# A change to a kernel

A Trainium2 kernel in Tile for eight cores. Each change is traced through the code before it is run; then its result is given, and at the end why.

## The inputs

From the reference program:

~~~python
D_MODEL = 2048
BATCH = 1
SEQ = 256
DEPTH = 2
GRID_W = 64
CTX_LEN = 256
N_MIXERS = 2
EPS = 1e-6
RWKV_HEAD = 64
RWKV_HEADS = D_MODEL // RWKV_HEAD
RWKV_LORA = max(32, int(round(1.8 * D_MODEL ** 0.5 / 32)) * 32)
RWKV_GN_EPS = 64e-5
N_SHIFT_TARGETS = 6
RET_HEADS = 8
RET_QK_HEAD = D_MODEL // RET_HEADS
RET_V_DIM = 2 * D_MODEL
RET_V_HEAD = RET_V_DIM // RET_HEADS
RET_IN_DIM = 2 * D_MODEL + 2 * RET_V_DIM
RET_CHUNK = 64
ROPE_BASE = 10000.0
N_RWKV_LAYERS = (DEPTH + N_MIXERS - 1) // N_MIXERS
N_RET_LAYERS = DEPTH // N_MIXERS
kernel_name = "hybrid_rwkv7_retention_dit_trunk"
F32 = jnp.float32
_first_inputs = setup_float32
~~~

The reference program's inputs, by name, type and shape, before any split over the cores:

~~~text
x: bfloat16 [1, 256, 2048]
c: bfloat16 [1, 2048]
ctx: bfloat16 [1, 256, 2048]
c_ctx: bfloat16 [2048]
ada_w: bfloat16 [2, 2048, 6144]
ada_b: bfloat16 [2, 6144]
norm_g: bfloat16 [2, 2048]
rk_mix: bfloat16 [1, 6, 2048]
rk_w_in: bfloat16 [1, 4, 2048, 2048]
rk_w0: bfloat16 [1, 2, 2048]
rk_w1: bfloat16 [1, 2, 2048, 96]
rk_w2: bfloat16 [1, 2, 96, 2048]
rk_a0: bfloat16 [1, 2, 2048]
rk_a1: bfloat16 [1, 2, 2048, 96]
rk_a2: bfloat16 [1, 2, 96, 2048]
rk_k_k: bfloat16 [1, 2048]
rk_k_a: bfloat16 [1, 2048]
rk_r_k: bfloat16 [1, 32, 64]
rk_ln_g: bfloat16 [1, 2048]
rk_ln_b: bfloat16 [1, 2048]
rk_w_out: bfloat16 [1, 2048, 2048]
rt_w_in: bfloat16 [1, 2048, 12288]
rt_decay_logit: bfloat16 [1, 2, 8]
rt_gn_g: bfloat16 [1, 4096]
rt_w_out: bfloat16 [1, 4096, 2048]
final_g: bfloat16 [2048]
~~~

## The kernel

This version passes the check below. Parts that the changes do not touch are left out, as marked.

~~~python
import contextlib
import math
import numpy as np
from concourse import mybir
import concourse.bass as bass
BF = mybir.dt.bfloat16
F16 = mybir.dt.float16
F32 = mybir.dt.float32
AF = mybir.ActivationFunctionType
OP = mybir.AluOpType
AX = mybir.AxisListType
P = 128
C8 = ("core_a", "core_b", "hbm")
GRP = [list(range(8))]
def input_shard_spec():
    return {
        "rk_w_in": (None, None, None, C8),
        "rk_w0": (None, None, C8),
        "rk_w2": (None, None, None, C8),
        "rk_a0": (None, None, C8),
        "rk_a2": (None, None, None, C8),
        "rk_k_k": (None, C8),
# ... lines 23 to 34 left out
    same = (s // 64) == (t // 64)
# ... lines 36 to 59 left out
def kernel(tc, ins, outs):
    nc = tc.nc
    V, S, PL, T = nc.vector, nc.scalar, nc.gpsimd, nc.tensor
    out = outs[0]
    early, late = _consts()
    CW = early.shape[1]
# ... lines 66 to 68 left out
    flip = [0]
    def evac(o, i):
        flip[0] ^= 1
        if flip[0]:
            V.tensor_copy(o, i)
        else:
            S.copy(o, i)
    def bcl(ap, n):
        return ap.unsqueeze(len(ap.shape)).to_broadcast(list(ap.shape) + [n])
    sb = tc.alloc_tile_pool(name="sb", bufs=1)
    pp = tc.alloc_tile_pool(name="pp", bufs=1, space=bass.MemoryType.PSUM)
    dp = sb
    def psA():
        return pp.tile([P, 512], F32, tag="pa", bufs=3, name="psa")
    def psB():
        return pp.tile([P, 512], F32, tag="pb", bufs=5, name="psb")
    def psBh(dt):
        return pp.tile([P, 1024], dt, tag="pb", bufs=5, name="psbh")
    def psX():
        return psB()
    def w4(shape, dt=BF):
        return sb.tile(shape, dt, tag="w4", bufs=8, name="w4")
    def q4(shape, dt):
        return sb.tile(shape, dt, tag="q4", bufs=6, name="q4")
    clk = [0.0]
    def mm_(out_, **k):
        clk[0] += 0.016 + 0.47e-3 * math.prod(out_.shape[1:])
        return tc.keep_in_program_order(T.matmul(out_, **k))
    def tp_(out_, *a):
        clk[0] += 0.016 + 0.47e-3 * math.prod(out_.shape[1:])
        return tc.keep_in_program_order(T.transpose(out_, *a))
    flags, held = {}, {}
    CAP = {"pre": 1, "st2": 1, "T": 2}
    def setf(f, lat=0.0):
        flags[f] = clk[0] + lat
    def unlock(l):
        held[l] -= 1
    def run(*gens):
        live = [[g_, 0.0, None] for g_ in gens]
        while live:
            pick, best = None, None
            for st in live:
                c_ = st[2]
                if c_ is None:
                    t_ = st[1]
                elif c_[0] == "w":
                    if c_[1] not in flags:
                        continue
                    t_ = max(st[1], flags[c_[1]])
                else:
                    if held.get(c_[1], 0) >= CAP[c_[1]]:
                        continue
                    t_ = st[1]
                if t_ <= clk[0]:
                    pick = st
                    break
                if best is None or t_ < best[0]:
                    best = (t_, st)
            if pick is None:
                assert best is not None, "streams are stuck"
                clk[0], pick = best
            if pick[2] is not None and pick[2][0] == "l":
                held[pick[2][1]] = held.get(pick[2][1], 0) + 1
            pick[2] = None
            r_ = next(pick[0], "end")
            if r_ == "end":
                live = [st for st in live if st is not pick]
            elif isinstance(r_, tuple):
                pick[2] = r_
            else:
                pick[1] = clk[0] + (r_ or 0.0)
    def ac_(*a, **k):
        return tc.keep_in_program_order(S.activation(*a, **k))
    def pl_tt(*a, **k):
        return tc.keep_in_program_order(PL.tensor_tensor(*a, **k))
    def pl_ts(*a, **k):
        return tc.keep_in_program_order(PL.tensor_scalar(*a, **k))
    idb = sb.tile([P, P], BF, name="idb")
    PL.memset(idb[:], 1.0)
    PL.affine_select(out=idb[:], in_=idb[:], pattern=[[1, P]], compare_op=OP.is_equal, fill=0.0, base=0, channel_multiplier=-1)
    idh = sb.tile([P, P], F16, name="idh")
    V.tensor_copy(idh[:], idb[:])
    ones = sb.tile([P, P], BF, name="ones")
    PL.memset(ones[:], 1.0)
    xt = []
    def load_x(i):
        t = w4([P, 2048])
        src = ins["ctx"][0] if i < 2 else ins["x"][0]
        nc.sync.dma_start(out=t[:], in_=src[(i % 2) * P : (i % 2 + 1) * P, :])
        xt.append(t)
    rowsA = sb.tile([P, P], BF, tag="rowsA", bufs=1, name="rowsA")
    rowsB = sb.tile([P, P], BF, name="rowsB")
# ... lines 161 to 166 left out
    lgr = sb.tile([P, 2], BF, name="lgr")
# ... lines 168 to 176 left out
    def load_ada(l, th):
        ws = []
        for h in range(2):
            w = w4([P, 8, 256])
            nc.sync.dma_start(
                out=w[:], in_=ins["ada_w"][l].rearrange("(k p) n -> p k n", p=P)[:, 8 * h : 8 * h + 8, bass.ds(pid * 256 + th * 2048, 256)]
            )
            ws.append(w)
        return ws
# ... lines 186 to 190 left out
    cst = sb.tile([P, CW], F16, name="cst")
    o = [0]
    def take(n):
        a = cst[:, o[0] : o[0] + n]
        o[0] += n
        return a
    LE, LT, GT, GE = take(P), take(P), take(P), take(P)
    CIND = take(2)
    MASKF, MASKR = take(P), take(P)
    LVL = [take(64) for _ in range(6)]
    I64 = take(64)
    CNT = take(6)
    eps = {}
    for v_ in (1e-6, 64e-5, 0.0):
        t_ = sb.tile([P, 1], F32, name=f"eps{len(eps)}")
        PL.memset(t_[:], v_)
        eps[v_] = t_
    def prsqrt(o_, t, mul, add):
        n_ = t.shape[0]
        S.activation(o_, t, AF.Sqrt, scale=mul, bias=eps[add][0:n_])
        V.reciprocal(o_, o_)
    lx = sb.tile([P, 2], F32, name="lx")
    lgs = sb.tile([P, 2], F32, name="lgs")
    lneg = sb.tile([P, 2], F32, name="lneg")
    l256 = sb.tile([P, 2], F32, name="l256")
    ldum = sb.tile([P, 1], F32, name="ldum")
# ... lines 217 to 223 left out
    colA = sb.tile([P, P], F32, name="colA")
    colB = sb.tile([P, P], F32, name="colB")
    def mkcol(rows, col):
        ps = psBh(BF)
        tp_(ps[:, 0:P], rows[:], idb[:])
        V.tensor_copy(col[:], ps[:, 0:P])
    mkcol(rowsA, colA)
    lora = sb.tile([97, 4, 2, 256], F16, tag="lora", bufs=1, name="lora")
    PL.memset(lora[96:97], 1.0)
    silc = sb.tile([P, 16, 2], F16, name="silc")
# ... lines 234 to 238 left out
    adao = sb.tile([P, 12, 2], F32, name="adao")
    ada0 = sb.tile([P, 8, 4, 2], F32, name="ada0")
    ada1 = sb.tile([P, 8, 8, 2], F32, name="ada1")
    def ada_mm(keys):
        for l, th in keys:
            w = adaw[l, th]
            ps = psB()
            for t2 in range(2):
                for kt in range(16):
                    mm_(ps[:, t2 * 2 : t2 * 2 + 2], lhsT=w[kt // 8][:, kt % 8, t2 * P : (t2 + 1) * P], rhs=silc[:, kt, :], start=(kt == 0), stop=(kt == 15))
            i0 = (l * 3 + th) * 2
            V.tensor_tensor(
                adao[:, i0 : i0 + 2, :], ps[:, 0:4].rearrange("p (t v) -> p t v", v=2), bcl(colB[:, 64 + i0 // 2 : 71 + i0 // 2 : 6], 2), op=OP.add
            )
    stack0 = contextlib.ExitStack()
    cc0 = stack0.enter_context(tc.collective(replica_groups=GRP, shared_outs=[ada0[:], lora[0:96], ada1[:]], sems=3))
    hT = sb.tile([P, 16, 512], F16, tag="hT", bufs=1, name="hT")
    ssq = sb.tile([P, 4], F32, name="ssq")
    dgs = sb.tile([P, 4, P], F16, tag="be", bufs=2, name="dgs")
    ssq2 = sb.tile([P, 4, 2], F32, name="ssq2")
    def xstat(n):
        jk = q4([P, 2048], F16)
        ac_(jk[:, 0:1024], xt[n][:, 0:1024], AF.Square, accum_out=ssq2[:, n, 0:1])
        jj = V.scalar_tensor_tensor(jk[:, 1024:2048], xt[n][:, 1024:2048], 1.0, xt[n][:, 1024:2048], op0=OP.mult, op1=OP.mult, accum_out=ssq2[:, n, 1:2])
        tc.keep_in_program_order(jj)
        V.tensor_tensor(ssq[:, n : n + 1], ssq2[:, n, 0:1], ssq2[:, n, 1:2], op=OP.add)
    def mk_gs(nm, g_col, shift, scale):
        G = sb.tile([P, 16, 2], F32, name="Gm" + nm)
        Sh = sb.tile([P, 16, 2], F32, name="Sh" + nm)
        pin = tc.keep_in_program_order if nm == "0" else (lambda i_: i_)
        pin(V.tensor_scalar(G[:].rearrange("p (r t) v -> p r t v", t=2), scale, 1.0, None, op0=OP.add))
        pin(V.tensor_tensor(G[:], G[:], bcl(g_col, 2), op=OP.mult))
        pin(V.tensor_copy(Sh[:].rearrange("p (r t) v -> p r t v", t=2), shift))
        return G, Sh
    def xdiag(n):
        ac_(ssq[:, n : n + 1], ssq[:, n : n + 1], AF.Sqrt, scale=1.0 / 2048, bias=eps[1e-6][:])
        V.reciprocal(ssq[:, n : n + 1], ssq[:, n : n + 1])
        V.tensor_scalar(dgs[:, n, :], idh[:], ssq[:, n : n + 1], None, op0=OP.mult)
    def xtrans(g, k2):
        ps = psB()
        for i in range(2):
            kt = k2 * 2 + i
            for n in range(2):
                mm_(ps[:, (i * 2 + n) * P : (i * 2 + n + 1) * P], lhsT=xt[g * 2 + n][:, kt * P : (kt + 1) * P], rhs=dgs[:, g * 2 + n, :], start=True, stop=True)
        evac(hT[:, 2 * k2 : 2 * k2 + 2, g * 256 : (g + 1) * 256], ps[:].rearrange("p (k t) -> p k t", k=2))
    def bcast0(sem, o_, i_, rep_):
        inc = cc0.remote_dma_broadcast_einops(o_, i_, remote_sem=cc0.sems[sem], repeat=rep_)
        return inc
    xstat(0)
# ... lines 288 to 299 left out
    def load_win(j, ws=None):
        win[j] = []
        for h in range(2):
            w = ws[h] if ws else w4([P, 8, 256])
            nc.sync.dma_start(out=w[:], in_=ins["rk_w_in"][0, j].rearrange("(k p) n -> p k n", p=P)[:, 8 * h : 8 * h + 8, :])
            win[j].append(w)
# ... lines 306 to 315 left out
    lt0 = sb.tile([P, 512], F16, name="lt0")
    nc.sync.dma_start(out=lt0[:], in_=cdram2[:, 0:512])
    bc = sb.tile([P, 5, 256], BF, name="bc")
    w2t = sb.tile([97, 4, 256], BF, tag="w2t", bufs=1, name="w2t")
    for i, (nm, bn_) in enumerate((("rk_w2", "rk_w0"), ("rk_a2", "rk_a0"))):
        nc.sync.dma_start(out=w2t[0:96, i * 2 : i * 2 + 2, :], in_=ins[nm][0].rearrange("d r n -> r d n"))
        nc.sync.dma_start(out=w2t[96:97, i * 2 : i * 2 + 2, :], in_=ins[bn_][0:1])
    for i, nm in enumerate(("rk_k_k", "rk_k_a", "rk_r_k", "rk_ln_g", "rk_ln_b")):
        src = ins[nm][:, :] if nm != "rk_r_k" else ins[nm].rearrange("o h n -> o (h n)")
        nc.sync.dma_start(out=bc[:, i, :], in_=src.to_broadcast([P, 256]))
# ... lines 326 to 331 left out
    for kt in range(16):
# ... lines 333 to 339 left out
    for k2 in range(8):
        ps = psB()
        for i in range(2):
            kt = k2 * 2 + i
# ... lines 344 to 354 left out
    dxT = sb.tile([P, 16, 512], F16, tag="dxT", bufs=1, name="dxT")
    SUB = OP.subtract
    def neg(k0, k1, sl):
        V.tensor_scalar(dxT[:, k0:k1, sl], hT[:, k0:k1, sl], -1.0, None, op0=OP.mult)
    def diff(k0, k1, dst0, src0, ln):
        e = pl_tt if dst0 < 256 and k0 in (4, 8) else V.tensor_tensor
        e(dxT[:, k0:k1, dst0 : dst0 + ln], hT[:, k0:k1, src0 : src0 + ln], hT[:, k0:k1, dst0 : dst0 + ln], op=SUB)
# ... lines 362 to 377 left out
    def mixcol(j, kt):
        return colA[:, 32 + j * 16 + kt : 33 + j * 16 + kt]
    def project(j, done, pool=(0, 1, 2, 3)):
        def mix(b4):
            t = q4([P, 4, 512], F16)
            for i in range(4):
                kt = b4 * 4 + i
                if i == 0 or (i == 3 and (b4 % 2 or b4 not in pool)):
                    V.tensor_scalar(t[:, i, :], dxT[:, kt, :], mixcol(j, kt), None, op0=OP.mult)
                elif i == 1 or b4 not in pool:
                    S.activation(t[:, i, :], dxT[:, kt, :], AF.Copy, scale=mixcol(j, kt))
                else:
                    pl_ts(t[:, i, :], dxT[:, kt, :], mixcol(j, kt), 0.0, op0=OP.mult, op1=OP.add)
            V.tensor_tensor(t[:], t[:], hT[:, b4 * 4 : b4 * 4 + 4, :], op=OP.add)
            return t
        nxt = mix(0)
        yield
        pa = [psA(), psA()]
        for b4 in range(4):
            xm, nxt = nxt, (mix(b4 + 1) if b4 < 3 else None)
            for i in range(4):
                kt = b4 * 4 + i
                for n in range(4):
                    mm_(pa[n // 2][:, (n % 2) * 256 : (n % 2) * 256 + 256], lhsT=xm[:, i, n * P : (n + 1) * P], rhs=win[j][kt // 8][:, kt % 8, :], start=(kt == 0 and n % 2 == 0), stop=(kt == 15 and n % 2 == 1))
                if kt == 15:
                    done(pa)
                yield
    def tok(dt, name, extra=(), **kw):
        return sb.tile([P, 4, *extra, 256], dt, name=name, **kw)
# ... lines 407 to 409 left out
    nrm = sb.tile([P, 16], F32, name="nrm")
    def done_k(pk):
        kkf = tok(F32, "kkf", tag="g4", bufs=2)
        sqs = sb.tile([P, 1024], F32, tag="g4", bufs=2, name="sqs")
# ... lines 414 to 422 left out
        for h in range(2):
            S.copy(k_t[:, 2 * h : 2 * h + 2, :], pk[h][:].rearrange("p (n c) -> p n c", n=2))
        V.reciprocal(nrm[:], nrm[:])
        V.tensor_tensor(kk[:].rearrange("p n (h c) -> p (n h) c", c=64), kkf[:].rearrange("p n (h c) -> p (n h) c", c=64), bcl(nrm[:], 64), op=OP.mult)
        V.tensor_scalar(nkk[:], kk[:], -0.5, None, op0=OP.mult)
    r_t = tok(F16, "r_t", tag="r_t", bufs=1)
    def done_r(pr):
        for h in range(2):
            evac(r_t[:, 2 * h : 2 * h + 2, :], pr[h][:].rearrange("p (n c) -> p n c", n=2))
    v_t = None
    def done_v(pv_):
        for h in range(2):
            vh = v_t[:, 2 * h : 2 * h + 2, :].rearrange("p n c -> p (n c)")
            S.copy(vh, pv_[h][:])
            vm = sb.tile([P, 8], F32, tag="bsum", bufs=2, name="vm")
            V.reduce_sum(vm[:], pv_[h][:].rearrange("p (g c) -> p g c", c=64), axis=AX.X)
            V.scalar_tensor_tensor(
                vc[:, 2 * h : 2 * h + 2, :].rearrange("p n (g c) -> p (n g) c", c=64), bcl(vm[:], 64), -1.0 / 64, pv_[h][:].rearrange("p (g c) -> p g c", c=64), op0=OP.mult, op1=OP.add
            )
    kds = tok(F16, "kds", tag="kds", bufs=1)
    def done_g(pg):
        for h in range(2):
            th = sb.tile([P, 512], F32, tag="ee", bufs=3, name="th")
            S.activation(th[:], pg[h][:], AF.Tanh, scale=0.5)
            V.scalar_tensor_tensor(lg_s[:, 2 * h : 2 * h + 2, :].rearrange("p n c -> p (n c)"), th[:], 1.0, pg[h][:], op0=OP.add, op1=OP.mult)
    def bonus(h):
        ns = slice(2 * h, 2 * h + 2)
        rr = ad_s[:, ns, :]
        pl_tt(rr, kds[:, ns, :], r_t[:, ns, :], op=OP.mult)
        pl_tt(rr, rr, bc[:, 2:3, :].to_broadcast([P, 2, 256]), op=OP.mult)
        bsum = sb.tile([P, 8], F32, tag="bsum", bufs=2, name="bsum")
        V.reduce_sum(bsum[:], rr.rearrange("p n (h c) -> p (n h) c", c=64), axis=AX.X)
        yield 4.0
        pl_tt(rr.rearrange("p n (h c) -> p (n h) c", c=64), v_t[:, ns, :].rearrange("p n (h c) -> p (n h) c", c=64), bcl(bsum[:], 64), op=OP.mult)
        pl_tt(rr, rr, bc[:, 4:5, :].to_broadcast([P, 2, 256]), op=OP.add)
    def gated(h):
        ns = slice(2 * h, 2 * h + 2)
        V.tensor_tensor(ad_s[:, ns, :], ad_s[:, ns, :], lg_s[:, ns, :], op=OP.mult)
        pl_tt(lg_s[:, ns, :], lg_s[:, ns, :], bc[:, 3:4, :].to_broadcast([P, 2, 256]), op=OP.mult)
    gk, gr = project(1, done_k, (3,)), project(0, done_r, ())
    next(gk)
    hm = sb.tile([P, 16, 2, 32], F16, tag="GM0", bufs=1, name="hm")
    dm = sb.tile([P, 16, 2, 32], F16, tag="GM1", bufs=1, name="dm")
    xls = []
    for g in range(2):
        S.copy(hm[:, :, g, :], hT[:, :, bass.ds(pid * 32 + g * 256, 32)])
        S.copy(dm[:, :, g, :], dxT[:, :, bass.ds(pid * 32 + g * 256, 32)])
    lo = sb.tile([96, 4, 64], F16, name="lo")
    psl = psB()
    for i in range(2):
        xl = sb.tile([P, 16, 64], F16, tag=f"GM{2 + i}", bufs=1, name="xl")
# ... lines 474 to 476 left out
    for _ in range(10):
# ... lines 478 to 497 left out
    for _ in gk:
# ... lines 499 to 501 left out
    hka = sb.tile([P, 256], F16, name="hka")
    omka = sb.tile([P, 256], F16, name="omka")
# ... lines 504 to 506 left out
    hc64 = sb.tile([P, 1], F32, name="hc64")
    PL.memset(hc64[:], -64.0 * hc)
    cbias = sb.tile([P, 2, 6], F32, name="cbias")
# ... lines 510 to 513 left out
    WC = sb.tile([P, 4, 4, 2], F32, name="WC")
    tA = [sb.tile([P, 4, 2, P], BF, name=f"tA{n}") for n in range(4)]
    GM = [sb.tile([P, 8, 2, P], BF, name=f"GM{n}") for n in range(4)]
    I64b = sb.tile([P, 64], BF, name="I64b")
    tc.keep_in_program_order(V.tensor_copy(I64b[:], I64))
    I8 = I64.unsqueeze(1).to_broadcast([P, 8, 64])
    NT = [GM[n][:, :, 0, 0:64] for n in range(4)]
    MK = [GM[n][:, :, 1, 0:64] for n in range(4)]
    RB = [GM[n][:, :, 0, 64:128] for n in range(4)]
    RK = [GM[n][:, :, 1, 64:128] for n in range(4)]
    TR, Xs = NT, MK
    ALS = {}
    def b2(ap):
        return ap.unsqueeze(1).to_broadcast([P, 2, 256])
    PRE = {}
    def pre(n):
        lsl = (n // 2, slice((n % 2) * P, (n % 2) * P + P))
        pw, pa_ = psB(), psB()
        for d in range(2):
            mm_(pw[:, d * 256 : d * 256 + 256], lhsT=lora[:, d, lsl[0], lsl[1]], rhs=w2t[:, d, :], start=True, stop=True)
        tw = sb.tile([P, 2, 256], F16, tag="tw", bufs=2, name="tw")
# ... lines 535 to 537 left out
        ta = sb.tile([P, 2, 256], F16, tag="a_", bufs=3, name="ta")
        S.activation(ta[:].rearrange("p d c -> p (d c)"), pa_[:], AF.Tanh, scale=0.5)
        yield 1.3
        bn = sb.tile([P, 2, 256], F16, tag="a_", bufs=3, name="bn")
        V.scalar_tensor_tensor(bn[:], ta[:], 1.0, b2(nkk[:, n, :]), op0=OP.add, op1=OP.mult)
        kd = sb.tile([P, 2, 256], F16, tag="a_", bufs=3, name="kd")
# ... lines 544 to 547 left out
        pss = []
        for i, (mf, mr) in enumerate(((LE, GE), (LT, GT), (GT, LT))):
            ps = psB()
            mm_(ps[:, 0:256], lhsT=mf, rhs=tw[:, 0, :], start=True, stop=True)
            mm_(ps[:, 256:512], lhsT=mr, rhs=tw[:, 1, :], start=True, stop=True)
            pss.append(ps)
        psw = psB()
        for d in range(2):
            for ct in range(2):
# ... lines 557 to 559 left out
        def ex(i, sg_, tg="eb", bufs=4):
            e = sb.tile([P, 2, 256], BF, tag=tg, bufs=bufs, name=tg)
            for d in range(2):
                S.activation(e[:, d, :], pss[i][:, d * 256 : d * 256 + 256], AF.Exp, scale=sg_ * hc, bias=cbias[:, (0 if sg_ > 0 else 1), 2 * i + d : 2 * i + d + 1])
            return e
        def tmp(nm):
            return sb.tile([P, 2, 256], BF, tag=nm, bufs=4 if nm == "al" else 2, name=nm)
        al, be, ka = tmp("al"), tmp("be"), tmp("ka")
# ... lines 568 to 579 left out
    def st2(n):
        epl, be, ka, tmp = PRE[n]
# ... lines 582 to 584 left out
        tB = sb.tile([P, 4, 2, P], BF, tag="tB", bufs=1, name="tB")
        for dst, pair in ((tB, (be, ka)), (tA[n], (al, ro))):
            ps = psBh(BF)
            for dc in range(4):
                for k3 in range(2):
                    tp_(ps[:, (dc * 2 + k3) * P : (dc * 2 + k3 + 1) * P], pair[k3][:, dc // 2, (dc % 2) * P : (dc % 2 + 1) * P], idb[:])
            S.copy(dst[:].rearrange("p a b t -> p (a b t)"), ps[:])
            yield 0.5
        for d in range(2):
# ... lines 594 to 597 left out
                    for hh in range(2):
                        for q in range(2):
                            mm_(
                                ps2[hh][q * 64 : q * 64 + 64, (ct * 2 + bk) * P : (ct * 2 + bk + 1) * P],
                                lhsT=tB[hh * 64 : hh * 64 + 64, d * 2 + ct, bk, q * 64 : q * 64 + 64],
                                rhs=tA[n][hh * 64 : hh * 64 + 64, d * 2 + ct, :, q * 64 : q * 64 + 64],
                                start=True,
                                stop=True,
                            )
            for hh in range(2):
                u0 = (d * 2 + hh) * 2
                V.tensor_tensor(
                    GM[n][:, u0 : u0 + 2].rearrange("p c b t -> p (c b) t"), ps2[hh][:, 0:512].rearrange("p (x t) -> p x t", t=P), mask, op=OP.mult
                )
            yield 0.2
    def umm(ps, lhs, rhs):
        for u in range(8):
            for q in range(2):
                qs = slice(q * 64, q * 64 + 64)
                mm_(ps[qs, u * 64 : u * 64 + 64], lhsT=lhs(u, qs), rhs=rhs(u, qs), start=True, stop=True)
    ORD = (0, 1, 3, 2)
    Tm, Tt = {}, {}
    def nlv(n, i, on_v=False):
        t = sb.tile([P, 8, 64], BF, tag="nl", bufs=4, name="nl")
        (V.tensor_tensor if on_v else pl_tt)(t[:], NT[n], LVL[i].unsqueeze(1).to_broadcast([P, 8, 64]), op=OP.mult)
        return t
    def newT(nm):
        return sb.tile([P, 8, 64], BF, tag=nm, bufs=3, name=nm)
    def v8(ps):
        return ps[:, 0:512].rearrange("p (u t) -> p u t", u=8)
    def tlev_a(n, i, nl):
        ps = psX()
        umm(ps, lambda u, qs: nl[qs, u, :], lambda u, qs: Tm[n][qs, u, :])
        Y = sb.tile([P, 8, 64], BF, tag="Y", bufs=4, name="Y")
        V.tensor_tensor(Y[:], v8(ps), I8, op=OP.add)
        return Y
    def tlev_b(n, i, Y):
        p2 = psX()
        umm(p2, lambda u, qs: Y[qs, u, :], lambda u, qs: Tt[n][qs, u, :])
        if i == 5:
            evac(TR[n], v8(p2))
            return
        p1 = psX()
        umm(p1, lambda u, qs: Tt[n][qs, u, :], lambda u, qs: Y[qs, u, :])
        a, b = newT("Tm"), newT("Tt")
        S.copy(b[:], v8(p2))
        S.copy(a[:], v8(p1))
        Tm[n], Tt[n] = a, b
    def csl(hh, ct):
        return slice(ct * P + hh * 64, ct * P + hh * 64 + 64)
    UQ = [(d, hh, ct, q) for d in range(2) for ct in range(2) for hh in range(2) for q in range(2)]
    def uix(d, hh, ct):
        return (d * 2 + hh) * 2 + ct
    def mm_hk(lhs, rhs):
        ps = [psB(), psB()]
        for d, hh, ct, q in UQ:
            qs = slice(q * 64, q * 64 + 64)
            po = ps[q][hh * 64 : hh * 64 + 64, (d * 2 + ct) * 64 : (d * 2 + ct) * 64 + 64]
            pairs = list(zip(lhs(d, hh, ct, qs), rhs(d, hh, ct, qs)))
            for i_, (l_, r_) in enumerate(pairs):
                mm_(po, lhsT=l_, rhs=r_, start=(i_ == 0), stop=(i_ == len(pairs) - 1))
        return [p_[:, 0:256].rearrange("p (a t) -> p a t", a=4) for p_ in ps]
    Ahs, DWs = {}, {}
    def st_ah(n):
        ps = psX()
        for d, hh, ct, q in UQ:
            qs = slice(q * 64, q * 64 + 64)
            u = uix(d, hh, ct)
            mm_(ps[qs, u * 64 : u * 64 + 64], lhsT=TR[n][qs, u, :], rhs=ALS[n][qs, d, csl(hh, ct)], start=True, stop=True)
        Ahs[n] = sb.tile([P, 8, 64], BF, tag="Y", bufs=4, name="Ah")
        evac(Ahs[n][:], v8(ps))
        DWs[n] = sb.tile([P, 4, 2, 64], F16, tag="nl", bufs=4, name="DW")
        V.tensor_tensor(DWs[n][:], I64.unsqueeze(1).unsqueeze(1).to_broadcast([P, 4, 2, 64]), bcl(WC[:, :, n, :], 64), op=OP.mult)
    def st_p(n):
        pm = mm_hk(lambda d, hh, ct, qs: (Ahs[n][qs, uix(d, hh, ct), :],), lambda d, hh, ct, qs: (bep[qs, n, d, csl(hh, ct)],))
        for q in range(2):
            V.tensor_tensor(PT[n][:, :, q, :], pm[q], DWs[n][:, :, q, :], op=OP.add)
    def st_r(n):
        pr = mm_hk(lambda d, hh, ct, qs: (Ahs[n][qs, uix(d, hh, ct), :],), lambda d, hh, ct, qs: (RB[n][qs, uix(d, hh, ct), :],))
        for q in range(2):
            rt = tA[n][:, :, 1, q * 64 : q * 64 + 64]
            V.tensor_tensor(rt, pr[q], rt, op=OP.add)
    v_t = tok(F16, "v_t", tag="v_t", bufs=1)
    vc = tok(F16, "vc")
    lg_s, ad_s = q4([P, 4, 256], F32), q4([P, 4, 256], F32)
    xoTs = []
    def ada_gen():
        for l, th in ((0, 2), (1, 0), (1, 1), (1, 2)):
            w = adaw[l, th]
            ps = psA()
            for t2 in range(2):
                for kt in range(16):
                    mm_(
                        ps[:, t2 * 2 : t2 * 2 + 2], lhsT=w[kt // 8][:, kt % 8, t2 * P : (t2 + 1) * P], rhs=silc[:, kt, :], start=(kt == 0), stop=(kt == 15)
                    )
                    if kt % 8 == 7:
                        yield
            i0 = (l * 3 + th) * 2
            V.tensor_tensor(
                adao[:, i0 : i0 + 2, :], ps[:, 0:4].rearrange("p (t v) -> p t v", v=2), bcl(colB[:, 64 + i0 // 2 : 71 + i0 // 2 : 6], 2), op=OP.add
            )
        ps = pp.tile([P, 1024], BF, tag="pa", bufs=3, name="psxo")
        for kt in range(16):
            tp_(ps[:, kt * 64 : kt * 64 + 64], xo[:, kt * P : (kt + 1) * P], idb[0:64, 0:64])
        xoTs.append(sb.tile([P, 16, 64], BF, name="xoT"))
        S.copy(xoTs[0][:].rearrange("p k t -> p (k t)"), ps[:])
        yield
    gv, gg = project(2, done_v), project(3, done_g)
    gate0 = sb.tile([P, 16, 2], F32, name="gate0")
    gate1 = sb.tile([P, 16, 2], F32, name="gate1")
    gsv = []
    def ada_bcast(inc):
        cc0.wait_inc(cc0.sems[2], inc, acquire=[ada1[:]])
        stack0.close()
        V.tensor_copy(gate0[:].rearrange("p (r t) v -> p r t v", t=2), ada1[:, :, 0:2, :])
        V.tensor_copy(gate1[:].rearrange("p (r t) v -> p r t v", t=2), ada1[:, :, 6:8, :])
        gsv[:] = mk_gs("1", colB[:, 16:32], ada1[:, :, 2:4, :], ada1[:, :, 4:6, :])
    def vsl(qs, n, hh, ct):
        return vc[qs, n, ct * P + hh * 64 : ct * P + hh * 64 + 64]
    TX = TR
    def st_x(n):
        ps = psX()
        umm(ps, lambda u, qs: MK[n][qs, u, :], lambda u, qs: vsl(qs, n, (u // 2) % 2, u % 2))
        evac(Xs[n], v8(ps))
    def st_tx(n):
        ps = psX()
        umm(ps, lambda u, qs: TR[n][qs, u, :], lambda u, qs: Xs[n][qs, u, :])
        evac(TX[n], v8(ps))
    def st_g(n):
        pg_ = mm_hk(
            lambda d, hh, ct, qs: (kap[qs, n, d, csl(hh, ct)], bep[qs, n, d, csl(hh, ct)]),
            lambda d, hh, ct, qs: (vsl(qs, n, hh, ct), TX[n][qs, uix(d, hh, ct), :]),
        )
        for q in range(2):
            evac(Gs[n][:, :, q, :], pg_[q])
    def tgen(n):
        nl = nlv(n, 0, n > 1)
        yield 0.8
        Tm[n], Tt[n] = newT("Tm"), newT("Tt")
        ps = psX()
        umm(ps, lambda u, qs: nl[qs, u, :], lambda u, qs: I64b[qs, :])
        V.tensor_tensor(Tm[n][:], v8(ps), I8, op=OP.add)
        V.tensor_tensor(Tt[n][:], nl[:], I8, op=OP.add)
        nl = nlv(n, 1, n > 1)
        yield 1.1
        for i in range(1, 6):
            Y = tlev_a(n, i, nl)
            yield 1.1
            tlev_b(n, i, Y)
            if i < 5:
                nl = nlv(n, i + 1, n > 1)
            yield 1.3
    PT = [sb.tile([P, 4, 2, 64], F16, name=f"PT{n}") for n in range(4)]
    Gs = {}
    def post(pair):
        if pair[0] == 0:
            g01 = q4([P, 2, 4, 2, 64], F32)
            Gs[0], Gs[1] = g01[:, 0], g01[:, 1]
        else:
            for n, t in ((2, "tB"), (3, "w2t")):
                Gs[n] = sb.tile([P, 4, 2, 64], F32, tag=t, bufs=1, name="gs")[:]
        for n in pair:
            st_ah(n)
            yield 0
            st_x(n)
            yield 0
        for n in pair:
            st_tx(n)
            yield 0.2
        setf(f"tx{pair[0]}", 0.5)
        for n in pair:
            st_p(n)
            yield 0.2
        for n in pair:
            st_g(n)
            yield 0.4
        yield 0.4
    Sst = [{}, {}]
    def scan(s0, s1):
        for s in range(s0, s1):
            for d in range(2):
                c = s if d == 0 else (3 - s if s < 4 else 11 - s)
                n, q = c // 2, c % 2
                Sn = sb.tile([P, 2, 64], BF, name=f"S{d}_{s + 1}")
                G_ = Gs[n][:, d * 2 : d * 2 + 2, q, :]
                if s == 0:
                    V.tensor_copy(Sn[:], G_)
                else:
                    ps = psB()
                    for ct in range(2):
                        for hh in range(2):
                            hs = slice(hh * 64, hh * 64 + 64)
                            mm_(ps[hs, ct * 64 : ct * 64 + 64], lhsT=PT[n][hs, d * 2 + ct, q, :], rhs=Sst[d][s][hs, ct, :], start=True, stop=True)
                    V.tensor_tensor(Sn[:], ps[:, 0:128].rearrange("p (a t) -> p a t", a=2), G_, op=OP.add)
                Sst[d][s + 1] = Sn
            yield 0.8
    po1 = [None, None]
    def st_o1(n):
        h = n // 2
        if po1[h] is None:
            po1[h] = psA()
        for ct in range(2):
            for hh in range(2):
                for q in range(2):
                    qs = slice(q * 64, q * 64 + 64)
                    c0 = (n % 2) * 256 + (ct * 2 + hh) * 64
                    po = po1[h][qs, c0 : c0 + 64]
                    for d in range(2):
                        mm_(po, lhsT=RK[n][qs, uix(d, hh, ct), :], rhs=vsl(qs, n, hh, ct), start=(d == 0), stop=False)
                        mm_(po, lhsT=RB[n][qs, uix(d, hh, ct), :], rhs=TX[n][qs, uix(d, hh, ct), :], start=False, stop=(d == 1))
    def side(pair):
        yield ("w", f"tx{pair[0]}")
        if pair[0]:
            yield ("w", "g")
        for n in pair:
            st_r(n)
            yield 0.1
        for n in pair:
            st_o1(n)
            yield 0.1
        setf(f"side{pair[0]}", 1.0)
    yT = sb.tile([P, 2, 512], BF, tag="yT", bufs=1, name="yT")
    hv = [{}, {}]
    def o_pso(h):
        pso = hv[h]["pso"] = [psB(), psB()]
        for n2 in range(2):
            n = 2 * h + n2
            for q in range(2):
                c = n * 2 + q
                qs = slice(q * 64, q * 64 + 64)
                for ct in range(2):
                    for hh in range(2):
                        hs = slice(hh * 64, hh * 64 + 64)
                        seq = [(d, s) for d, s in ((0, c), (1, 3 - c if c < 4 else 11 - c)) if s > 0]
                        for i, (d, s) in enumerate(seq):
                            mm_(
                                pso[hh][qs, (n2 * 2 + ct) * 64 : (n2 * 2 + ct) * 64 + 64],
# ... lines 835 to 839 left out
    def o_a(h):
        oc = hv[h]["oc"] = sb.tile([P, 4, 2, 64], F32, tag="ee", bufs=3, name="oc")
        for hh in range(2):
            S.copy(oc[:, :, hh, :], hv[h]["pso"][hh][:, 0:256].rearrange("p (c t) -> p c t", t=64))
        hv[h]["o4"] = oc[:].rearrange("p c h t -> p (c h) t")
        hv[h]["of"] = oc[:].rearrange("p c h t -> p (c h t)")
        V.tensor_tensor(hv[h]["of"], hv[h]["of"], po1[h][:], op=OP.add)
    def o_c(h):
        sq = hv[h]["sq"] = sb.tile([P, 8, 64], F32, tag="r_t", bufs=1, name="osq")
        S.activation(sq[:], hv[h]["o4"], AF.Square)
    def o_d(h):
        va = hv[h]["va"] = sb.tile([P, 8], F32, tag="va", bufs=2, name="va")
        V.reduce_sum(va[:], hv[h]["sq"][:], axis=AX.X)
        S.activation(va[:], va[:], AF.Sqrt, scale=1.0 / 64, bias=eps[64e-5][:])
    def o_d2(h):
        lg = lg_s[:, 2 * h : 2 * h + 2, :].rearrange("p n c -> p (n c)")
        V.tensor_tensor(hv[h]["of"], hv[h]["of"], lg, op=OP.mult)
    def o_e(h):
        va = hv[h]["va"]
        V.reciprocal(va[:], va[:])
        V.tensor_tensor(hv[h]["o4"], hv[h]["o4"], bcl(va[:], 64), op=OP.mult)
    def o_f(h):
        yb = sb.tile([P, 512], BF, tag="eb", bufs=4, name="yb")
        V.tensor_tensor(yb[:], hv[h]["of"], ad_s[:, 2 * h : 2 * h + 2, :].rearrange("p n c -> p (n c)"), op=OP.add)
        ps = psBh(BF)
        for ct in range(2):
            for n2 in range(2):
                tp_(ps[:, (ct * 2 + n2) * P : (ct * 2 + n2 + 1) * P], yb[:, n2 * 256 + ct * P : n2 * 256 + (ct + 1) * P], idb[:])
        S.copy(yT[:, :, h * 256 : (h + 1) * 256], ps[:, 0:512].rearrange("p (c t) -> p c t", c=2))
    def outs(h):
        o_pso(h)
        ac_(ldum[:], eps[1e-6][:], AF.Sqrt)
        o_a(h)
        o_c(h)
        o_d2(h)
        o_d(h)
        o_e(h)
        yield 5.5
        o_f(h)
        yield 0.9
    rw = ins["rt_w_in"][0].rearrange("(k p) n -> p k n", p=P)
    def load_qk(lst, base):
        for h in range(2):
            w = w4([P, 8, 256])
            nc.sync.dma_start(out=w[:], in_=rw[:, 8 * h : 8 * h + 8, bass.ds(pid * 256 + base, 256)])
            lst.append(w)
    def load_vg(eng, lst, base):
        for h in range(4):
            w = w4([P, 4, 512])
            eng.dma_start(out=w[:], in_=rw[:, 4 * h : 4 * h + 4, bass.ds(pid * 512 + base, 512)])
            lst.append(w)
    def front(n, prev):
        yield ("l", "pre")
        if prev is not None:
            yield ("w", f"st2{prev}")
        for l_ in pre(n):
            yield l_
        unlock("pre")
        setf(f"pre{n}", 2.0)
        yield ("w", "r")
        yield ("w", f"pre{n}")
        yield ("l", "st2")
        for l_ in st2(n):
            yield l_
        unlock("st2")
        setf(f"st2{n}")
        yield 0.9
        yield ("l", "T")
        for l_ in tgen(n):
            yield l_
        unlock("T")
        setf(f"T{n}")
    def s_r():
        for _ in gr:
            yield 0
        setf("r", 0.8)
    def s_v():
        yield ("w", "r")
        for _ in gv:
            yield 0.3
        setf("v", 0.8)
    def s_ada():
        yield ("w", "v")
        yield ("w", "g")
        for _ in ada_gen():
            yield 0
        inc = bcast0(2, ada1[:].rearrange("p r a v -> p r (a v)"), adao[:, 4:12, :].rearrange("p a v -> p (a v)"), "R p f -> S p R f")
        setf("ada")
        yield 5.0
        ada_bcast(inc)
        setf("ada1")
    def s_g():
        yield ("w", "v")
        for _ in gg:
            yield 0.5
        setf("g", 3.0)
    def s_bon(h):
        yield ("w", "v")
        yield ("w", f"pre{2 * h}")
        yield ("w", f"pre{2 * h + 1}")
        for l_ in bonus(h):
            yield l_
        yield ("w", "g")
        gated(h)
        setf(f"bon{h}", 1.0)
    dmk = sb.tile([P, 4, 256], F16, name="dmk")
    wo, wq, wk, wv, wg, wro = [], [], [], [], [], []
    def s_dmk():
        yield ("w", "T0")
        DIFF = lt0[:]
        l16 = sb.tile([P, 1], F32, name="l16")
        PL.memset(l16[:], -math.log(16.0))
        tc.keep_in_program_order(V.tensor_scalar(l256[:], l256[:], -math.log(16.0), None, op0=OP.add))
        d2 = sb.tile([P, 512], F32, tag="ee", bufs=3, name="d2")
        d3 = sb.tile([P, 512], F32, tag="ee", bufs=3, name="d3")
        ac_(d2[:], DIFF, AF.Exp, scale=lgs[:, 0:1], bias=l256[:, 0:1])
        ac_(d3[:], DIFF, AF.Exp, scale=lneg[:, 1:2], bias=l256[:, 1:2])
        dmc = dmk[:, 0:2, :].rearrange("p a b -> p (a b)")
        dml = dmk[:, 2:4, :].rearrange("p a b -> p (a b)")
        V.tensor_tensor(dmc, d2[:], d3[:], op=OP.add)
        tc.keep_in_program_order(V.tensor_scalar(d2[:], DIFF, 0.0, lgs[:, 0:1], op0=OP.max, op1=OP.mult))
        tc.keep_in_program_order(V.tensor_scalar(d3[:], DIFF, 0.0, lneg[:, 1:2], op0=OP.min, op1=OP.mult))
        V.tensor_tensor(d2[:], d2[:], d3[:], op=OP.add)
        ac_(dml, d2[:], AF.Exp, bias=l16[:])
    def s_loads():
        yield ("w", "v")
        yield ("w", "ada")
        for ct in range(2):
            w = w4([P, 2048])
            nc.sync.dma_start(out=w[:], in_=ins["rk_w_out"][0].rearrange("(c p) n -> p c n", p=P)[:, ct, :])
            wo.append(w)
        load_qk(wk, 2048)
        load_vg(nc.sync, wv, 4096)
        load_qk(wq, 0)
        setf("loads", 3.0)
    rs1 = sb.tile([P, 2, 32], F32, tag="rowsA", bufs=1, name="rs1")
    def evac_g(o_, i_, sc):
        flip[0] ^= 1
        if flip[0]:
            V.tensor_scalar(o_, i_, sc, None, op0=OP.mult)
        else:
            S.activation(o_, i_, AF.Copy, scale=sc)
    def wout(cc, g):
        for dt in range(16):
            if dt % 2 == 0:
                pa = psA()
            for ct in range(2):
                mm_(
                    pa[:, (dt % 2) * 256 : (dt % 2) * 256 + 256], lhsT=wo[ct][:, dt * P : (dt + 1) * P], rhs=yT[:, ct, g * 256 : (g + 1) * 256], start=(ct == 0), stop=(ct == 1)
                )
            if dt % 2:
                for i in range(2):
                    evac_g(EX['ys'][:, dt - 1 + i, g * 256 : (g + 1) * 256], pa[:, i * 256 : i * 256 + 256], gate0[:, dt - 1 + i, g : g + 1])
                yield
            if dt % 8 == 7:
                c = dt // 8
                cc.remote_dma_broadcast_einops(
                    EX['rec'][:, g, c], EX['ys'][:, 8 * c : 8 * c + 8, g * 256 : (g + 1) * 256], remote_sem=cc.sems[g * 2 + c], rearrange="R p x (S t) -> S p R x t"
                )
    def xnext(cc, g):
        pst = psB()
        sq1 = sb.tile([P, 16, 32], BF, tag="tw", bufs=2, name="sq1")
        h1 = sb.tile([P, 16, 32], F16, tag="a_", bufs=3, name="h1")
        x1g = sb.tile([P, 16, 32], F32, tag="ee", bufs=3, name="x1g")
        pss = []
        for c in range(2):
            ks = slice(8 * c, 8 * c + 8)
            ps = psB()
            pss.append(ps)
            mm_(ps[:, 0:256], lhsT=idb[:], rhs=xoTs[0][:, ks, g * 32 : g * 32 + 32], start=True, stop=False)
            cc.wait_inc(cc.sems[g * 2 + c], 16, acquire=[EX['rec'][:, g, c]])
# ... lines 1011 to 1025 left out
        if g == 1:
            EX["x1h"] = x1h = sb.tile([P, 2, 16, 32], BF, tag="v_t", bufs=1, name="x1h")
            for c in range(2):
                ks = slice(8 * c, 8 * c + 8)
                pv = pss[c][:, 0:256].rearrange("p (x t) -> p x t", t=32)
                S.copy(x1h[:, 0, ks, :], pv)
                V.tensor_tensor(x1h[:, 1, ks, :], pv, x1h[:, 0, ks, :], op=OP.subtract)
    def hsl(kt, g, a, b):
        return EX['h1T'][g][kt // 8][:, kt % 8, a:b]
    psk, psv = [None, None], [None] * 4
    def ret(g):
        psk[g] = psA()
        psv[2 * g], psv[2 * g + 1] = psB(), psB()
        if g:
            psk.append(psA())
        for kt in range(16):
            st, sp = kt == 0, kt == 15
# ... lines 1043 to 1051 left out
                        psk[2][:, ct * 256 : ct * 256 + 256], lhsT=wq[kt // 8][:, kt % 8, ct * P : (ct + 1) * P], rhs=hsl(kt, g, 0, 256), start=(st and ct == 0), stop=(sp and ct == 1)
                    )
            yield
    cch = {}
    EX = {}
    KV = {}
    def alloc_exchange():
        EX['rec'] = sb.tile([P, 2, 2, 8, 8, 32], BF, tag="hT", bufs=1, name="rec")
        EX['ys'] = sb.tile([P, 16, 512], BF, tag="dxT", bufs=1, name="ys")
        EX['h1T'] = [[sb.tile([P, 8, 256], F16, tag=f"GM{i}", bufs=1, name="h1T") for i in range(2)], [q4([P, 8, 256], F16) for i in range(2)]]
        return EX['rec'], EX['h1T']
    class Late:
        def __getattr__(self, k_):
            return getattr(cch["cc"], k_)
    cc = Late()
    stack = contextlib.ExitStack()
    def open_exchange():
        rec_, h1T_ = alloc_exchange()
        cch["cc"] = stack.enter_context(tc.collective(replica_groups=GRP, shared_outs=[rec_[:]] + [t[:] for hg in h1T_ for t in hg], sems=8))
    def s_a():
        yield ("w", "T0")
        yield ("w", "T1")
        yield ("w", "v")
        for l_ in post((0, 1)):
            yield l_
        for l_ in scan(0, 4):
            yield l_
        setf("scanA")
        yield ("w", "side0")
        yield ("w", "bon0")
        for l_ in outs(0):
            yield l_
        yield ("w", "loads")
        yield ("w", "ada1")
        open_exchange()
        for _ in wout(cc, 0):
            yield 0
        yield 3.5
        for l_ in xnext(cc, 0):
            yield l_
        setf("h1c", 4.0)
    def s_b():
        yield ("w", "T3")
        yield ("w", "T2")
        for l_ in post((3, 2)):
            yield l_
        yield ("w", "scanA")
        for l_ in scan(4, 7):
            yield l_
        yield ("w", "side3")
        yield ("w", "bon1")
        for l_ in outs(1):
            yield l_
        for _ in wout(cc, 1):
            yield 0
        yield 3.5
        for l_ in xnext(cc, 1):
            yield l_
    def s_ret():
        yield ("w", "h1c")
        for c in range(2):
            cc.wait_inc(cc.sems[4 + c], 16, acquire=[EX['h1T'][0][c][:]])
        for _ in ret(0):
            yield 0
        KV["k"] = sb.tile([P, 2, 2, 256], F16, tag="kds", bufs=1, name="kT")
        KV["v"] = q4([P, 4, 512], F16)
        S.copy(KV["k"][:, :, 0, :], psk[0][:].rearrange("p (c t) -> p c t", c=2))
        for n in range(2):
            evac(KV["v"][:, n, :], psv[n][:])
    with stack:
        run(front(0, None), s_r(), front(1, None), s_a(), side((0, 1)), s_v(), s_bon(0), s_dmk(), front(3, 0), s_bon(1), s_g(), front(2, 1), s_b(), side((3, 2)), s_ada(), s_loads(), s_ret())
        for ct in range(2):
            V.tensor_copy(ldum[:], wo[ct][:, 0:1])
        for c in range(2):
            cc.wait_inc(cc.sems[6 + c], 16, acquire=[EX['h1T'][1][c][:]])
    kT, vv = KV["k"], KV["v"]
    load_vg(nc.sync, wg, 8192)
    for h in range(4):
        w = w4([P, 2048])
        nc.sync.dma_start(out=w[:], in_=ins["rt_w_out"][0].rearrange("(c p) n -> p c n", p=P)[:, h, :])
        wro.append(w)
    lt = q4([P, 512], F16)
    nc.sync.dma_start(out=lt[:], in_=cdram2[:, 512:1024])
    COS, SIN = lt[:, 0:256], lt[:, 256:512]
    gnb = sb.tile([P, 512], BF, tag="be", bufs=2, name="gnb")
    nc.sync.dma_start(out=gnb[:], in_=ins["rt_gn_g"][:, :].to_broadcast([P, 512]))
    qT = sb.tile([P, 2, 256], F16, tag="Tm", bufs=3, name="qT")
    for _ in ret(1):
        pass
    psq = psk[2]
    def rope(dst, a, b):
        ts = [sb.tile([P, 256], F32, tag="nl", bufs=4, name="rp") for _ in range(4)]
        V.tensor_tensor(ts[0][:], a, COS, op=OP.mult)
        V.tensor_tensor(ts[1][:], b, SIN, op=OP.mult)
        V.tensor_tensor(ts[2][:], a, SIN, op=OP.mult)
        V.tensor_tensor(ts[3][:], b, COS, op=OP.mult)
        V.tensor_tensor(dst(0), ts[0][:], ts[1][:], op=OP.subtract)
        V.tensor_tensor(dst(1), ts[2][:], ts[3][:], op=OP.add)
    rope(lambda i: kT[:, i, 1, :], psk[1][:, 0:256], psk[1][:, 256:512])
    rope(lambda i: qT[:, i, :], psq[:, 0:256], psq[:, 256:512])
    for n in range(2, 4):
        S.copy(vv[:, n, :], psv[n][:])
    psg = [psB(), psB()]
    sgs = []
    for n in range(2):
        for kt in range(16):
            mm_(psg[n][:], lhsT=hsl(kt, 1, n * P, (n + 1) * P), rhs=wg[kt // 4][:, kt % 4, :], start=(kt == 0), stop=(kt == 15))
        sg = sb.tile([P, 512], F32, tag="ee", bufs=3, name="sg2")
        S.activation(sg[:], psg[n][:], AF.Silu)
        V.tensor_tensor(sg[:], sg[:], gnb[:], op=OP.mult)
        sgs.append(sg)
    S.activation(ldum[:], eps[1e-6][:], AF.Sqrt)
    sm = sb.tile([P, 4, 256], BF, tag="yT", bufs=1, name="sm")
    for m2 in range(2):
        ps = psB()
        for i in range(2):
            for kt in range(2):
                mm_(ps[:, i * 256 : i * 256 + 256], lhsT=kT[:, kt, m2, i * P : (i + 1) * P], rhs=qT[:, kt, :], start=(kt == 0), stop=(kt == 1))
        V.tensor_tensor(sm[:, m2 * 2 : m2 * 2 + 2, :], ps[:].rearrange("p (i t) -> p i t", i=2), dmk[:, m2 * 2 : m2 * 2 + 2, :], op=OP.mult)
    y2T = sb.tile([P, 4, 256], BF, tag="kds", bufs=1, name="y2T")
    psos = [psA(), psA()]
    for n in range(2):
        for m in range(4):
            mm_(psos[n][:], lhsT=sm[:, m, n * P : (n + 1) * P], rhs=vv[:, m, :], start=(m == 0), stop=(m == 3))
    for n in range(2):
        os_ = sb.tile([P, 1], F32, tag="os_", bufs=2, name="os_")
        jk = sb.tile([P, 512], BF, tag="eb", bufs=4, name="jk2")
        S.activation(jk[:], psos[n][:], AF.Square, accum_out=os_[:])
        prsqrt(os_[:], os_[:], 1.0 / 512, 1e-6)
        y2 = sb.tile([P, 512], BF, tag="tw", bufs=2, name="y2")
        V.scalar_tensor_tensor(y2[:], psos[n][:], os_[:], sgs[n][:], op0=OP.mult, op1=OP.mult)
        ps = psBh(BF)
        for c in range(4):
            tp_(ps[:, c * P : (c + 1) * P], y2[:, c * P : (c + 1) * P], idb[:])
        evac(y2T[:, :, n * P : (n + 1) * P], ps[:, 0 : 4 * P].rearrange("p (c t) -> p c t", c=4))
    zr = sb.tile([P, 2, 4096], BF, tag="dxT", bufs=1, name="zr")
    zs = zr[:, 0].rearrange("p (k t) -> p k t", t=256)
    rec2 = zr[:, 1].rearrange("p (c r k t) -> p c r k t", c=2, r=8, k=8)
    fin = sb.tile([P, 8, 512], BF, tag="hT", bufs=1, name="fin")
    zf = sb.tile([P, 16, 32], BF, tag="a_", bufs=3, name="zf")
    sq2 = sb.tile([P, 16, 32], BF, tag="tw", bufs=2, name="sq2")
    zt = sb.tile([P, 512], BF, tag="eb", bufs=4, name="zt")
    with tc.collective(replica_groups=GRP, shared_outs=[rec2, fin[:]], sems=3) as cc:
        for c in range(2):
            for d2_ in range(4):
                pa = psA()
                for i in range(2):
                    dt = c * 8 + d2_ * 2 + i
                    for ct in range(4):
                        mm_(pa[:, i * 256 : i * 256 + 256], lhsT=wro[ct][:, dt * P : (dt + 1) * P], rhs=y2T[:, ct, :], start=(ct == 0), stop=(ct == 3))
                for i in range(2):
                    dt = c * 8 + d2_ * 2 + i
                    evac_g(zs[:, dt, :], pa[:, i * 256 : i * 256 + 256], gate1[:, dt, 1:2])
            cc.remote_dma_broadcast_einops(rec2[:, c], zs[:, 8 * c : 8 * c + 8, :], remote_sem=cc.sems[c], rearrange="R p x (S t) -> S p R x t")
        pst2 = psB()
        pzt = psBh(BF)
        for c in range(2):
            ks = slice(8 * c, 8 * c + 8)
            ps = psB()
            for i in range(2):
                mm_(ps[:, 0:256], lhsT=idb[:], rhs=EX["x1h"][:, i, ks, :], start=(i == 0), stop=False)
# ... lines 1213 to 1224 left out
        rs2 = sb.tile([P, 1], F32, name="rs2")
# ... lines 1226 to 1231 left out
    for qd in range(4):
        (nc.sync, nc.scalar)[qd % 2].dma_start(out=ov[qd], in_=fin[32 * qd : 32 * qd + 32])
    pp.release()
    sb.release()
~~~

## The check

Each version is built for the chip and then run in the instruction-level simulator with its race detector on. The run must end, and the outputs must be finite and agree with the reference within bounds. A version can fail by a data race, a semaphore race, a deadlock, NaN or inf, wrong values, a read of memory that it has not written, or a refusal by the build. The simulator fills memory that was never written with NaN and refuses most reads of bytes that still belong to an earlier tile. Tile gives a tile its slot at its first write; tiles of one tag take their slots in the order in which the code first writes them, while other ready work may be reordered; a deadlock over slots is found when the kernel is built.

## Change 1, to the kernel above

~~~diff
--- before.py
+++ after.py
@@ -665,7 +665,7 @@
             u = uix(d, hh, ct)
             mm_(ps[qs, u * 64 : u * 64 + 64], lhsT=TR[n][qs, u, :], rhs=ALS[n][qs, d, csl(hh, ct)], start=True, stop=True)
         Ahs[n] = sb.tile([P, 8, 64], BF, tag="Y", bufs=4, name="Ah")
-        evac(Ahs[n][:], v8(ps))
+        S.copy(Ahs[n][:], v8(ps))
         DWs[n] = sb.tile([P, 4, 2, 64], F16, tag="nl", bufs=4, name="DW")
         V.tensor_tensor(DWs[n][:], I64.unsqueeze(1).unsqueeze(1).to_broadcast([P, 4, 2, 64]), bcl(WC[:, :, n, :], 64), op=OP.mult)
     def st_p(n):
@@ -684,19 +684,18 @@
     def ada_gen():
         for l, th in ((0, 2), (1, 0), (1, 1), (1, 2)):
             w = adaw[l, th]
-            ps = psA()
+            ps = psB()
             for t2 in range(2):
                 for kt in range(16):
                     mm_(
                         ps[:, t2 * 2 : t2 * 2 + 2], lhsT=w[kt // 8][:, kt % 8, t2 * P : (t2 + 1) * P], rhs=silc[:, kt, :], start=(kt == 0), stop=(kt == 15)
                     )
-                    if kt % 8 == 7:
-                        yield
             i0 = (l * 3 + th) * 2
             V.tensor_tensor(
                 adao[:, i0 : i0 + 2, :], ps[:, 0:4].rearrange("p (t v) -> p t v", v=2), bcl(colB[:, 64 + i0 // 2 : 71 + i0 // 2 : 6], 2), op=OP.add
             )
-        ps = pp.tile([P, 1024], BF, tag="pa", bufs=3, name="psxo")
+            yield
+        ps = psBh(BF)
         for kt in range(16):
             tp_(ps[:, kt * 64 : kt * 64 + 64], xo[:, kt * P : (kt + 1) * P], idb[0:64, 0:64])
         xoTs.append(sb.tile([P, 16, 64], BF, name="xoT"))
@@ -718,18 +717,18 @@
     def st_x(n):
         ps = psX()
         umm(ps, lambda u, qs: MK[n][qs, u, :], lambda u, qs: vsl(qs, n, (u // 2) % 2, u % 2))
-        evac(Xs[n], v8(ps))
+        S.copy(Xs[n], v8(ps))
     def st_tx(n):
         ps = psX()
         umm(ps, lambda u, qs: TR[n][qs, u, :], lambda u, qs: Xs[n][qs, u, :])
-        evac(TX[n], v8(ps))
+        S.copy(TX[n], v8(ps))
     def st_g(n):
         pg_ = mm_hk(
             lambda d, hh, ct, qs: (kap[qs, n, d, csl(hh, ct)], bep[qs, n, d, csl(hh, ct)]),
             lambda d, hh, ct, qs: (vsl(qs, n, hh, ct), TX[n][qs, uix(d, hh, ct), :]),
         )
         for q in range(2):
-            evac(Gs[n][:, :, q, :], pg_[q])
+            S.copy(Gs[n][:, :, q, :], pg_[q])
     def tgen(n):
         nl = nlv(n, 0, n > 1)
         yield 0.8
@@ -920,9 +919,10 @@
         setf("v", 0.8)
     def s_ada():
         yield ("w", "v")
-        yield ("w", "g")
-        for _ in ada_gen():
-            yield 0
+        for i_, _ in enumerate(ada_gen()):
+            yield 0.2
+            if i_ == 1:
+                yield ("w", "g8")
         inc = bcast0(2, ada1[:].rearrange("p r a v -> p r (a v)"), adao[:, 4:12, :].rearrange("p a v -> p (a v)"), "R p f -> S p R f")
         setf("ada")
         yield 5.0
@@ -930,13 +930,17 @@
         setf("ada1")
     def s_g():
         yield ("w", "v")
-        for _ in gg:
-            yield 0.5
+        for i_, _ in enumerate(gg):
+            if i_ == 9:
+                setf("g8")
+            yield 0.25
         setf("g", 3.0)
     def s_bon(h):
         yield ("w", "v")
         yield ("w", f"pre{2 * h}")
         yield ("w", f"pre{2 * h + 1}")
+        yield ("w", "T0")
+        yield ("w", "T1")
         for l_ in bonus(h):
             yield l_
         yield ("w", "g")
@@ -1119,7 +1123,7 @@
         for n in range(2):
             evac(KV["v"][:, n, :], psv[n][:])
     with stack:
-        run(front(0, None), s_r(), front(1, None), s_a(), side((0, 1)), s_v(), s_bon(0), s_dmk(), front(3, 0), s_bon(1), s_g(), front(2, 1), s_b(), side((3, 2)), s_ada(), s_loads(), s_ret())
+        run(front(0, None), s_r(), front(1, None), s_a(), side((0, 1)), s_v(), s_ada(), s_bon(0), s_dmk(), front(3, 0), s_bon(1), s_g(), front(2, 1), s_b(), side((3, 2)), s_loads(), s_ret())
         for ct in range(2):
             V.tensor_copy(ldum[:], wo[ct][:, 0:1])
         for c in range(2):
~~~

### Trace

1. The hunks, in order.
 - `st_ah`, `st_x`, `st_tx`, `st_g`: `evac` becomes `S.copy`. Sources are `pb` banks; destinations are `Ahs` (tag Y), `Xs`, `TX` (GM tiles) and `Gs`.
 - `ada_gen`: tag `pa` becomes `pb`, there is one yield per group instead of four, and the `xo` transposes go to `psBh(BF)`.
 - `s_ada`: the wait on "g" goes. After two groups it waits on the new flag "g8".
 - `s_g`: sets "g8" at `i_ == 9` and yields 0.25.
 - `s_bon`: extra waits on T0 and T1.
 - `run`: `s_ada()` moves up, behind `s_v()`.

2. Is `S.copy` legal at each place? ScalarE reads fp32 PSUM and writes SBUF. `Xs[n]` is `GM[n][:, :, 1, 0:64]`, an [P, 8, 64] view with partitions on dim 0, and `v8(ps)` has the same shape. `pg_[q]` is [P, 4, 64], as is `Gs[n][:, :, q, :]`. In `st_tx`, TX is TR, and the copy overwrites what its own matmuls and those of `st_ah` read. All of those are written earlier in the code, so Tile tracks a write after read. `evac` already chose this call on every second use.

3. `flip` now advances less often, so later `evac` and `evac_g` calls may change engine. Both branches compute the same copy or scale on engines with PSUM access. The Trainium skill's PSUM page makes two engines on one bank × quadrant a collision, so the dependencies must hold. They are derived from the tile accesses whichever engine is picked, and Tile serialises same-bank pairs of two engines.

4. Does `ada_gen` still compute the same sums? `psB()` is [P, 512] F32, one bank, as `psA()` is. Per group, t2=0 runs kt 0..15 into columns 0:2, then t2=1 starts at kt=0 into columns 2:4. That second start clears the bank's bits, by the skill's PSUM page, but columns 0:2 are already finished and their data stays. `V.tensor_tensor` then reads `ps[:, 0:4]`. The last tile, `psBh(BF)`, is [P, 1024] bf16, 2 KiB. It takes 16 transposes of 64 columns, 1024 in all, with even unit-step runs starting on 4-byte boundaries, and `S.copy` reads everything written.

5. Can the new `pb` users close a cycle over 5 banks with the pinned PE order? Each ada step takes one bank, fills it and evacuates it before its yield, so nothing is held over a switch of streams. `tlev_b` (p2, p1) and `mm_hk` (two banks) are existing steps that need two at once between the same streams; ada needs one. `pre` holds some banks across yields, and part of it is left out; its printed part creates `pss` with 3 tiles and `psw`. With four held, one bank would remain, which is enough for ada. Later holders are `xnext` (pst and two `pss`, 3) and `ret(0)` (psv, 2), together 5. `xnext(cc, 0)` follows `yield ("w", "ada1")`, hence all ada groups. So ada never meets those.

6. The `pa` side: `gg` holds 2 and `po1[0]` may hold 1, so 3 of 3. The old "g" wait kept an ada `pa` tile from becoming the fourth. Ada no longer uses `pa`, so dropping that wait removes nothing needed there. `side((3, 2))` keeps its own `("w", "g")` before `po1[1]`.

7. Does the "g8" flag always arrive? `project` yields once after `mix(0)` and then once per kt, 17 in all, indices 0..16. Index 9 is after kt=8. `s_g` waits only on "v". `s_ada`: i_=0 is group (0,2), i_=1 is group (1,0) and then the wait, i_=2 and 3 are the other groups, i_=4 is the `xo` transpose; then `bcast0`. No flag cycle: g needs v, ada needs v and g8.

8. w4 has 8 slots: could a group now placed before the rest of `gg` read a weight tile whose slot only `gg` releases? At "v", the w4 tiles of win[1], win[0] and win[2] have been read. At most win[3]'s two tiles remain, which leaves six slots for (0,2), (1,0) and (1,1).
 - Group (0,2) ends with its two tiles dead, so (1,2) can take those without waiting for win[3][1], which is read up to kt=15.
 - The lines that issue the adaw and win loads, and any `ws` tiles passed to `load_win`, are left out, as is where `xo` lives. Nothing printed makes a first group need a slot of win[3].
 - `s_loads` still waits on "ada", so its w4 tiles come after every ada read.

9. Moving the broadcast earlier: `bcast0` reads `adao[:, 4:12, :]`, written by four groups with i0 = 4, 6, 8, 10, all before the loop ends. `ada1` has its own tile, and `cc0.wait_inc(cc0.sems[2], inc, ...)` still precedes `gate0`, `gate1` and `mk_gs`. `stack0.close()` comes before "ada1", and `open_exchange` waits on that flag.

10. The exchange reuses tags hT and dxT, which `gg` reads. With ada no longer behind the end of `gg`, is that still ordered? `s_a` waits on "bon0", and `s_bon` waits on "g" before `gated`, so the whole of `gg` is emitted before `alloc_exchange`.

11. Later `bonus`: `osq` in `outs(0)` takes tag r_t (bufs 1), while `bonus(1)` reads `r_t`. Could bonus(1) now come too late?
 - Its flags are v, pre2, pre3, T0, T1. `s_a` itself waits on T0, T1 and v, then goes through `post`, `scan(0, 4)`, "side0" and "bon0", whose `gated` follows a 4.0 yield.
 - `front(2, 1)` may enter `pre(2)` at "st21", ahead of the five levels of `tgen(1)` at over 2 units each. So bonus(1) is emitted around T1, well before `o_c(0)`.
 - The new flags add only what `s_a` already needs, so r_t is released first.
 - bsum has 2 slots, one per half; the `vm` tiles precede them.

12. Other ring tags under the shifted clock: Y holds Ahs[0], Ahs[1] and at most one Y for each of T3 and T2, 4 of 4; nl holds DW0, DW1 and one per T stream, 4 of 4. q4 holds lg_s, ad_s, g01 and the mix tiles of `gg`, two or three at a time, within 6. The yield of 0.25 changes only the model clock.

13. Weighing: no data dependency is lost, and every removed wait is covered by the new bank tag or by "bon0". The riskiest new access is the read of `adaw` weights for (1,1) and (1,2) in the middle of `gg`. It is closed by the slots that win[2] and group (0,2) free, though the load lines are unseen. A slot deadlock is the leading alternative. The forecast is a pass.

Verdict before the run: it passes the check (chance of passing: 80 in 100).

### Result

The version passed the check.

## Why change 1 passed

A near version deadlocked:

~~~text
concourse.bass_interp.DeadlockException: Deadlock detected!
Tile psa_2406 (needed by I-2407, InstMatmult from kernel.py::96) is waiting for a slot of tag 'pa' of pool 'pp' (bufs=3); all of that tag's slots are held by psa_2228, psa_2393, psa_2394.
Tile w4_644 (needed by I-645, InstDMACopy from kernel.py::496) is waiting for a slot of tag 'w4' (without tag= or offset=, a tile's tag is its name) of pool 'sb' (bufs=8); all of that tag's slots are held by w4_624, w4_626, w4_632, w4_634, w4_636, w4_638, w4_640, w4_642.
If the tiles on a line above must be live at the same time, raise bufs= for their tag or give some of them another tag.
[cut]
~~~

From that version to this one:

~~~diff
--- before.py
+++ after.py
@@ -685,5 +685,5 @@
         for l, th in ((0, 2), (1, 0), (1, 1), (1, 2)):
             w = adaw[l, th]
-            ps = psA()
+            ps = psB()
             for t2 in range(2):
                 for kt in range(16):
@@ -691,11 +691,10 @@
                         ps[:, t2 * 2 : t2 * 2 + 2], lhsT=w[kt // 8][:, kt % 8, t2 * P : (t2 + 1) * P], rhs=silc[:, kt, :], start=(kt == 0), stop=(kt == 15)
                     )
-                    if kt % 8 == 7:
-                        yield
             i0 = (l * 3 + th) * 2
             V.tensor_tensor(
                 adao[:, i0 : i0 + 2, :], ps[:, 0:4].rearrange("p (t v) -> p t v", v=2), bcl(colB[:, 64 + i0 // 2 : 71 + i0 // 2 : 6], 2), op=OP.add
             )
-        ps = pp.tile([P, 1024], BF, tag="pa", bufs=3, name="psxo")
+            yield
+        ps = psBh(BF)
         for kt in range(16):
             tp_(ps[:, kt * 64 : kt * 64 + 64], xo[:, kt * P : (kt + 1) * P], idb[0:64, 0:64])
@@ -923,5 +922,5 @@
         for i_, _ in enumerate(ada_gen()):
             yield 0.2
-            if i_ == 7:
+            if i_ == 1:
                 yield ("w", "g8")
         inc = bcast0(2, ada1[:].rearrange("p r a v -> p r (a v)"), adao[:, 4:12, :].rearrange("p a v -> p (a v)"), "R p f -> S p R f")
~~~

The easiest place to break was the three-slot tag `pa`. `gg` takes two tiles at once in `pa = [psA(), psA()]` and holds them until `done_g`. `po1[0]` is a third, held from `st_o1` to `o_a`. With "g" no longer awaited, ada work runs beside both, and `mm_` pins every matmul in program order. A fourth `pa` tile whose first matmul is pinned ahead of matmuls that the release of these three still needs stops the build.

The near version still had `ps = psA()` in `ada_gen`, with a yield inside the `kt` loop. At `i_ == 7` it had yielded eight times, so it stopped for "g8" after the last matmul of group (1,0) and before its `V.tensor_tensor`, still holding the tile. That stop alone closes no cycle, because the `V.tensor_tensor` is not pinned and needs no later matmul; the yields inside a group can, because they let other streams' pinned matmuls fall ahead of the group's own. Its message shows the excess: `psa_2406` waits while `psa_2228`, `psa_2393` and `psa_2394` hold the tag. The adjacent pair is likely `gg`'s. Of the other two, one is likely ada's and one `po1[0]`; the message does not say which. The `w4_644` line is likely a consequence, since blocked matmuls release no weights.

In the passing version `ps = psB()` takes ada off `pa`, and the yield after `V.tensor_tensor` means no stream switch falls between a group's matmuls and its evacuation. The rule, three slots and a pinned order, comes from the code and the message.

On a chip. No chip run of this version is shown, and a pass in the simulator leaves that open.

The trace in hindsight. The forecast was right. Steps 5 and 6 decided it: ada fills and evacuates one `pb` bank before its yield, while `gg` and `po1[0]` make 3 of 3 on `pa`. One sentence of step 12 is false: the yield of 0.25 does not change only the model clock, because `run` picks the next stream by it and so it can also change the pinned order; the pass shows that this did no harm. The near message bears out step 6's fear of a fourth `pa` tile. The pass settles, for the build and the simulator, the open doubts of step 5 (banks held in `pre`), step 8 (the eight `w4` slots) and step 11 (`r_t` released in time). Step 5 rested partly on left-out lines of `pre`, step 8 on unseen loads of `adaw` and `win`, and step 11 on an estimated stream order.

To carry over. When a flag wait between cooperating streams is dropped, count the tiles of each PSUM tag that can be live together under the pinned matmul order, and check whether any yield falls between a tile's first matmul and its evacuation.
